# A change to a kernel

A Trainium2 kernel in Tile. Each change is traced through the code before it is run; then its result is given, and at the end why.

## The inputs

From the reference program:

~~~python
D_MODEL = 2048
BATCH = 1
SEQ = 256
DEPTH = 2
CTX_LEN = 256
GRID_W = 64
D_MIX = D_MODEL
HEAD_DIM = 128
ATTN_W = D_MIX // 2
N_HEADS = ATTN_W // HEAD_DIM
N_KV_HEADS = 2
GQA_GROUP = N_HEADS // N_KV_HEADS
KV_W = N_KV_HEADS * HEAD_DIM
POOL_W = D_MIX // 4
POOL_WINDOWS = (2, 4, 8, 16)
POOL_GROUPS = len(POOL_WINDOWS)
POOL_GC = POOL_W // POOL_GROUPS
FOURIER_W = D_MIX - ATTN_W - POOL_W
FOURIER_GROUPS = 4
FOURIER_GC = FOURIER_W // FOURIER_GROUPS
OFF_Q = 0
OFF_K = OFF_Q + ATTN_W
OFF_V = OFF_K + KV_W
OFF_POOL = OFF_V + KV_W
OFF_FOURIER = OFF_POOL + POOL_W
OFF_GATE = OFF_FOURIER + FOURIER_W
IN_W = OFF_GATE + D_MIX
Q_BLOCK = 128
ROPE_THETA = 10000.0
AXIS_ROT = HEAD_DIM // 2
EPS = 1e-6
kernel_name = "hybrid_gqa_pool_fourier_prefix_dit"
_drawn_inputs = setup_inputs
def setup_inputs(seed: int = 0) -> dict:
    key = jax.random.key(seed)
    ks = jax.random.split(key, 20)
    f32 = jnp.float32
    nrm = lambda k, shape: jax.random.normal(k, shape, f32)
    return {
        "x": nrm(ks[0], (BATCH, SEQ, D_MODEL)),
        "c": nrm(ks[1], (BATCH, D_MODEL)),
        "ctx": nrm(ks[2], (BATCH, CTX_LEN, D_MODEL)),
        "c_ctx": nrm(ks[3], (D_MODEL,)),
        "ada_w": nrm(ks[4], (DEPTH, D_MODEL, 3 * D_MODEL)) * (0.5 * D_MODEL ** -0.5),
        "ada_b": nrm(ks[5], (DEPTH, 3 * D_MODEL)) * 0.01,
        "norm_g": 1.0 + 0.02 * nrm(ks[6], (DEPTH, D_MODEL)),
        "w_in": nrm(ks[7], (DEPTH, D_MODEL, IN_W)) * (D_MODEL ** -0.5),
        "q_norm_g": 1.0 + 0.02 * nrm(ks[8], (DEPTH, HEAD_DIM)),
        "k_norm_g": 1.0 + 0.02 * nrm(ks[9], (DEPTH, HEAD_DIM)),
        "pool_w": nrm(ks[10], (DEPTH, POOL_GROUPS, POOL_GC, POOL_GC)) * (POOL_GC ** -0.5),
        "pool_scale": 1.0 + 0.02 * nrm(ks[11], (DEPTH, POOL_W)),
        "fourier_w": nrm(ks[12], (DEPTH, FOURIER_GROUPS, FOURIER_GC, FOURIER_GC)) * (FOURIER_GC ** -0.5),
        "w_out": nrm(ks[13], (DEPTH, D_MIX, D_MODEL)) * (D_MIX ** -0.5),
        "final_norm_g": 1.0 + 0.02 * nrm(ks[14], (D_MODEL,)),
    }
def setup_inputs(seed=0):
    import zlib
    import numpy as np
    out = dict(_drawn_inputs(seed))
    spreads = {}
    factors = {'ctx': 5.366,
     'ada_b': 8.0,
     'norm_g': 8.0,
     'q_norm_g': 8.0,
     'k_norm_g': 8.0,
     'pool_scale': 8.0,
     'final_norm_g': 2.787}
    for name, (base, spread) in spreads.items():
        noise = np.random.default_rng([zlib.crc32(name.encode()), seed]).standard_normal(out[name].shape)
        drawn = base * np.exp(spread * noise) if base else spread * noise
        out[name] = __import__('jax').numpy.asarray(drawn.astype(out[name].dtype))
    for name, factor in factors.items():
        out[name] = (out[name] * factor).astype(out[name].dtype)
    return out
~~~

## The kernel

This version passes the check below. Parts that the changes do not touch are left out, as marked.

~~~python
import math
from contextlib import ExitStack
import numpy as np
import concourse.bacc as bacc
import concourse.bass as bass
import concourse.tile as tile
from concourse import mybir
from concourse._compat import with_exitstack
from concourse.bass_utils import run_bass_kernel_spmd
F32 = mybir.dt.float32
F32R = mybir.dt.float32r
I32 = mybir.dt.int32
BF16 = mybir.dt.bfloat16
AF = mybir.ActivationFunctionType
ALU = mybir.AluOpType
AX = mybir.AxisListType
P = 128
D = 2048
KT = D // P
N = 256
C = 256
T = N + C
NH = 8
EPS = 1e-6
WINDOWS = (2, 4, 8, 16)
AHEAD = 400
ST = 4
KS = 8
ND = (0, 0, 0, 0, 0, 1, 1, 1, 1, 1)
KG = 4
NE = 3
DLOW = -60
LAG_K = 13.0
PFK, QK, Q0 = 2, 1, 1
RATE = 14
LOOK = 42
LATE = 40
WIDE = 3
TJ = 2
T2 = 11
LEAD = 3
LAG_S, LAG_T, LAG_E, LAG_Q = 4.3, 1.4, 5.6, 0.0
GROUPS = (1, 1, 2, 2, 2, 2, 2, 2, 1, 1)
LOW = -400
CHAIN = 200
PRE = 6
FILL = ((1.69, 1.5, 0.55, 1.43, 1.0), (0.04, 1.61, 0.01, 0.66, 0))
VB, VG, VF, VS, VC, VW = 0, 96, 128, 144, 152, 184
@with_exitstack
def backbone(
    ctx: ExitStack,
    tc: tile.TileContext,
    xT: bass.AP,
    vec: bass.AP,
    ada0: bass.AP,
    adar: bass.AP,
    wb: bass.AP,
    wg: bass.AP,
    wo: bass.AP,
    wot: bass.AP,
    fgr: bass.AP,
    wgs: bass.AP,
    gqk: bass.AP,
    pw: bass.AP,
    fw: bass.AP,
    rope: bass.AP,
    band: bass.AP,
    icnt: bass.AP,
    dft0: bass.AP,
    cc: bass.AP,
    ident: bass.AP,
    out: bass.AP,
):
    nc = tc.nc
    V, S, G, PE = nc.vector, nc.scalar, nc.gpsimd, nc.tensor
    const = ctx.enter_context(tc.tile_pool(name="const", bufs=1))
    hp = ctx.enter_context(tc.tile_pool(name="hp", bufs=1))
    ap_ = ctx.enter_context(tc.tile_pool(name="ap", bufs=1))
    wp = ctx.enter_context(tc.tile_pool(name="wp", bufs=3))
    t2p = ctx.enter_context(tc.tile_pool(name="t2p", bufs=T2))
    sp = ctx.enter_context(tc.tile_pool(name="sp", bufs=4))
    mm = ctx.enter_context(tc.tile_pool(name="mm", bufs=4, space=bass.MemoryType.PSUM))
    sm = ctx.enter_context(tc.tile_pool(name="sm", bufs=4, space=bass.MemoryType.PSUM))
    late = {"f4": ctx.enter_context(tc.tile_pool(name="f4p", bufs=4))}
    count = [0]
    def name(s):
        count[0] += 1
        return f"{s}_{count[0]}"
    def t2(s, shape=(P, 512), dt=F32):
        return t2p.tile(list(shape), dt, tag="t2", name=name(s))
    def mmt():
        return mm.tile([P, 512], F32, tag="mm", name=name("mm"))
    def smt():
        return sm.tile([P, 512], F32, tag="sm", name=name("sm"))
    vt = const.tile([P, VW], F32, name="vt")
    nc.sync.dma_start(vt, vec)
    abq = const.tile([P, 2, 2, KT, 2], F32, name="abq")
    xk = [ap_.tile([P, 4, T], F32, tag=f"A{g}", name=f"x0_{g}") for g in range(4)]
    def load_x(g, n):
        for j in range(0, 4, n):
            nc.sync.dma_start(xk[g][:, j : j + n], xT[:, 4 * g + j : 4 * g + j + n])
    idt = const.tile([P, P], F32, name="idt")
    ones = const.tile([P, P], F32, name="ones")
    V.memset(ones, 1.0)
    epst = const.tile([P, 1], F32, name="epst")
    V.memset(epst, EPS)
    acc = const.tile([P, 64, 2, 2], F32, name="acc")
    V.memset(acc, 0.0)
    ab = [const.tile([P, 2, KT, 2], F32, name=f"ab{l}") for l in range(2)]
    gate = [const.tile([P, KT, 2], F32, name=f"gate{l}") for l in range(2)]
    adab = vt[:, VB : VB + 96]
    ng = vt[:, VG : VG + 32]
    fg = vt[:, VF : VF + 16]
    psc = vt[:, VS : VS + 8]
    def silu(dst, src, tmp):
        S.activation(tmp, src, AF.Tanh, scale=0.5)
        V.tensor_scalar(tmp, tmp, 1.0, 0.5, op0=ALU.add, op1=ALU.mult)
        V.tensor_mul(dst, tmp, src)
    def split(src, hi, lo):
        i = S.copy(hi, src)
        V.tensor_sub(lo, src, hi.bitcast(F32))
        return i
    def wpiece(ap, shape):
        with tc.high_priority(offset=ahead[0]):
            raw = wp.tile(list(shape), F32, tag="raw", name=name("raw"))
            nc.sync.dma_start(raw, ap)
            hi = wp.tile(list(shape), F32R, tag="whi", name=name("whi"))
            lo = wp.tile(list(shape), F32R, tag="wlo", name=name("wlo"))
            pace[0] = split(raw, hi, lo)
        return hi, lo
    pace = [None]
    ahead = [0]
    def store_cb(cvk, tp):
        PE.transpose(tp, cvk, idt)
        crow = t2("crow", (32, P))
        S.copy(crow, tp)
        dp = ctx.enter_context(tc.tile_pool(name="dp", bufs=1, space=bass.MemoryType.DRAM))
        cd = dp.tile([32, P], F32, name="cd")
        late["store"] = lambda: nc.sync.dma_start(cd, crow)
        late["cd"] = cd.rearrange("(v k) p -> v (k p)", v=2)
        late["gd"] = dp.tile([KT, P], F32, name="gd")
    def ada_units():
# ... lines 143 to 150 left out
        for seg in segs:
            h = seg[0][1]
            with tc.high_priority(offset=LOW):
                cbt = rp.tile([P, 2, 1024], F32, tag="cbt", bufs=1, name=name("cbt"))
                for v in range(2 if seg[0][0] < 48 else 1):
                    nc.sync.dma_start(cbt[:, v], late["cd"][v, 1024 * h : 1024 * h + 1024].partition_broadcast(P))
            for u, _ in seg:
                with tc.high_priority(offset=LOW):
                    raw = rp.tile([P, 1024], F32, tag="araw", bufs=3, name=name("araw"))
                    d = nc.sync.dma_start(raw, adar[u, h])
                    tc.add_manual_dep(
                        d.ins, pace[0].ins.name, mybir.DependencyInfo(mybir.DependencyClass.Sync, mybir.DependencyReason.DATA)
                    )
                    for v in range(2 if u < 48 else 1):
                        junk = rp.tile([P, 1024], BF16, tag="ajunk", bufs=1, name=name("ajunk"))
# ... lines 166 to 172 left out
    def fill(n=1):
        owed[0] += n
        while owed[0] >= 1 and done[0] < 128:
            owed[0] -= 1
            if next(ada, None) is not None:
                done[0] += 1
    def fill_to(n):
        while done[0] < n:
            fill()
        owed[0] = 0.0
    def ada_cols(dst, u0, b0):
        n = KT
        V.tensor_reduce(dst, acc[:, u0 : u0 + n].rearrange("p u h v -> p u v h"), axis=AX.X, op=ALU.add)
        V.tensor_add(dst, dst, adab[:, b0 : b0 + n].unsqueeze(2).to_broadcast([P, n, 2]))
    def scale_cols(dst, l):
        V.tensor_scalar(dst, dst, 1.0, None, op0=ALU.add)
        V.tensor_mul(dst, dst, ng[:, l * KT : (l + 1) * KT].unsqueeze(2).to_broadcast([P, KT, 2]))
    def rstd_row(ss, r):
        S.activation(r, ss, AF.Sqrt, bias=epst, scale=1.0 / D)
        V.reciprocal(r, r)
        return r
    def rsqrt_small(ss, n, final):
        v = sp.tile([P, n], F32, tag="nv", name=name("nv"))
        V.tensor_scalar(v, ss, 1.0 / P, EPS, op0=ALU.mult, op1=ALU.add)
        y = sp.tile([P, n], F32, tag="ny", name=name("ny"))
        t = sp.tile([P, n], F32, tag="nt", name=name("nt"))
# ... lines 199 to 207 left out
    class H:
        def __init__(self, nt, tag, rot=0):
            self.both = [hp.tile([P, 2, nt], F32R, tag=f"h{(k + rot) % KT}", name=name(tag)) for k in range(KT)]
            self.hi = [t[:, 0] for t in self.both]
            self.lo = [t[:, 1] for t in self.both]
    def make_h(h, k, x, rstd, l, vs=(0, 1)):
        xn = x if vs == (1,) else t2("xn", (P, T))
        al = slice(vs[0] * N, vs[-1] * N + N)
        V.tensor_mul(xn[:, al], x[:, al], rstd[:, al])
        for v in vs:
            c = slice(v * N, v * N + N)
            a1, a0 = ab[l][:, 1, k, v : v + 1], ab[l][:, 0, k, v : v + 1]
            if l == 1:
                S.activation(xn[:, c], xn[:, c], AF.Identity, bias=a0, scale=a1)
            else:
                V.tensor_scalar(xn[:, c], xn[:, c], a1, a0, op0=ALU.mult, op1=ALU.add)
        split(xn[:, al], h.hi[k][:, al], h.lo[k][:, al])
    class Side:
        def __init__(self):
            self.q, self.t = [], 0.0
        def add(self, key, gen, delay, after=None):
            self.q.append([key, gen, self.t + delay, after])
        def step(self, e):
            try:
                cost, lag = next(e[1])
                self.t += cost
                e[2] = self.t + lag
            except StopIteration:
                self.q.remove(e)
        def tick(self, dt):
            self.t += dt
            for e in self.q[:WIDE]:
                if e[2] <= self.t and not any(o[0] == e[3] for o in self.q):
                    self.step(e)
                    return
        def finish(self, key):
            while any(e[0] == key for e in self.q):
                self.step(self.q[0])
    side = Side()
    def b_piece(h, accs, kk, hi, lo, ks=0):
        for tt, a in enumerate(accs):
            c = slice(tt * P, tt * P + P)
            for j in range(2):
                k = 2 * kk + j
                mm3(a, h.hi[k][:, c], h.lo[k][:, c], hi[:, j], lo[:, j], k == ks, k == KT - 1)
                side.tick(0.64)
    def b_chunk(l, ch, h, ntt, nfill, ks=0):
        accs = [mmt() for _ in range(ntt)]
        for kk in range(ks // 2, 8):
            hi, lo = wpiece(wb[l, ch, kk], (P, 2, 512))
            b_piece(h, accs, kk, hi, lo, ks)
            fill(nfill)
        return accs
# ... lines 261 to 277 left out
    def evac_tok(accs, ntt, ncol=512):
        hi, lo = pair8(ntt, (512,))
        with tc.high_priority(offset=AHEAD):
            for tt in range(ntt):
                split(accs[tt], hi[:, tt], lo[:, tt])
        return hi, lo
    def pair8(n, rest):
        q8 = late["q8"]
        if n == 4:
            return [q8.tile([P, n, *rest], F32R, tag="q8", name=name("q8")) for _ in range(2)]
        t = q8.tile([P, 2, n, *rest], F32R, tag="q8", name=name("q8"))
        return t[:, 0], t[:, 1]
    def mm3(o, ah, al, bh, bl, start=True, stop=True):
        PE.matmul(o, ah, bh, start=start, stop=False)
        PE.matmul(o, ah, bl, start=False, stop=False)
        PE.matmul(o, al, bh, start=False, stop=stop)
    def pool_branch(l, u, mixed, off, nst):
# ... lines 295 to 297 left out
        def second(g, zs):
            y = smt()
            PE.matmul(y[:, :nt], pwt[:, g], zs, start=True, stop=True)
            for s in range(nst):
                V.scalar_tensor_tensor(
                    mixed[2][:, g, off + s * N : off + s * N + N], y[:, s * N : s * N + N], psc[:, l * 4 + g : l * 4 + g + 1], it[:, g],
                    op0=ALU.mult, op1=ALU.mult,
                )
        for g in range(4):
            z = smt()
            for s in range(nst):
                for mt in range(2):
                    for i in range(2):
                        PE.matmul(
                            z[:, s * N : s * N + N], u[i][:, 2 * s + mt, g * P : g * P + P], br[g][:, mt],
                            start=mt == 0 and i == 0, stop=mt == 1 and i == 1,
                        )
            zs = t2("z", (P, nt))
            S.copy(zs, z[:, :nt])
            yield 0.43 * nst, 1.0
            if prev:
# ... lines 319 to 322 left out
    def f4(s, shape, dt=F32R):
        return late["f4"].tile(list(shape), dt, tag="f4", name=name(s))
    def fourier_loads(l):
        fwt = t2("fw", (P, 512))
        nc.sync.dma_start(fwt, fw[l])
        cct = t2("cct", (P, 2, P))
        nc.sync.dma_start(cct, cc)
        tabs.update(fw=(fwt, cct))
    def pool_tables(l):
        pwt = t2("pw", (P, 4, P))
        nc.sync.dma_start(pwt, pw[l])
        it = f4("icnt", (P, 4, N), F32)
        nc.sync.dma_start(it, icnt)
        br = []
        for g in range(4):
            bt = t2("band", (P, 2, N))
            nc.sync.dma_start(bt, band[g])
            if g % 2 == 0:
                b2 = f4("bandr", (P, 2, 2, N))
            br.append(b2[:, g % 2])
            S.copy(br[g], bt)
        tabs.update(p=(pwt, it, br))
    def fourier_tables(l):
# ... lines 346 to 348 left out
        dr = wp.tile([P, 2, N], F32, tag="raw", name=name("dft"))
# ... lines 350 to 362 left out
    def fourier_branch(l, u, mixed, off, nst):
# ... lines 364 to 367 left out
        def second(g, z):
# ... lines 369 to 375 left out
            ws = t2("w", (P, nst, H2))
            S.copy(ws, wv)
            d = mixed[3][:, g, off : off + nt].rearrange("p (s n) -> p s n", s=nst)
            S.copy(d[:, :, 0 : H2 + 1 : H2], yv[:, :, 0 : H2 + 1 : H2])
            V.tensor_add(d[:, :, 1:H2], yv[:, :, 1:H2], ws[:, :, 1:])
            V.tensor_sub(d[:, :, H2 + 1 :], yv[:, :, 1:H2], ws[:, :, 1:])
# ... lines 382 to 395 left out
    def rope_tables(l):
# ... lines 397 to 400 left out
        gc = const.tile([P, 2, P], F32, tag="gc", name=name("gc"))
        V.tensor_copy(gc, gt[:, 0:4:2])
        tb_ = []
        for w in range(2):
            tb = const.tile([P, 2, 2, P], F32, tag=f"tab{w}", name=name("tab"))
            for i in range(2):
                V.tensor_mul(tb[:, i], rt[:, i], gt[:, 2 * w + i].unsqueeze(1).to_broadcast([P, 2, P]))
            tb_.append(tb)
        tabs.update(gc=gc, tb=tb_)
    tabs = {}
    def head_rstd(raws, nh, final):
        ss = sp.tile([P, len(raws), nh], F32, tag="ss", name=name("ss"))
        for i, (tt, r) in enumerate(raws):
            sq = t2("sq", (P, nh, P))
            S.activation(sq, r.rearrange("p (h d) -> p h d", d=P), AF.Square)
            V.tensor_reduce(ss[:, i], sq, axis=AX.X, op=ALU.add)
        return rsqrt_small(ss.rearrange("p a b -> p (a b)"), len(raws) * nh, final)
    def rope_one(tt, r, nh, w):
        gc, tb = tabs["gc"], tabs["tb"][w]
# ... lines 420 to 434 left out
    def evac_raw(accs):
        res = []
        with tc.high_priority(offset=AHEAD):
            for tt, a in enumerate(accs):
                r = t2("raw")
                S.copy(r, a)
                res.append((tt, r))
        return res
    def k_prep(kraw, kT):
        yk = head_rstd(kraw, 2, 1.0)
        kos = [rope_one(tt, r, 2, 1) for tt, r in kraw]
        for tt, ko in enumerate(kos):
            for hh in range(2):
                S.activation(ko[:, hh], ko[:, hh], AF.Copy, scale=yk[:, 2 * tt + hh : 2 * tt + hh + 1])
# ... lines 449 to 456 left out
    def q_prep(qraw, qT, rq):
        rq.append(head_rstd(qraw, 4, P ** -0.5))
        for tt, r in qraw:
            qo = rope_one(tt, r, 4, 0)
            yield 0.0, 3.0 if tt == 0 else 1.0
            tp = smt()
            for hh in range(4):
                PE.transpose(tp[:, hh * P : hh * P + P], qo[:, hh], idt)
            c = slice(tt * P, tt * P + P)
            split(tp.rearrange("p (h n) -> p h n", h=4), qT[0][:, :, c], qT[1][:, :, c])
            yield 0.43, 0.0
    def attention(g, qt, qT, rq, kT, vv, mixed, off):
        rq = rq[0]
        kts = range(4) if qt < 2 else range(2, 4)
        k0, nk = kts[0] * P, len(kts) * P
        c = slice(qt * P, qt * P + P)
        ck = slice(k0, k0 + nk)
        cg = slice(g * P, g * P + P)
        ps = []
        nm = sp.tile([P, 3, 4], F32, tag="nm", name=name("nm"))
        for h in range(4):
# ... lines 478 to 487 left out
            S.activation(p[:, :nk], p[:, :nk], AF.Copy, scale=nm[:, 2, h : h + 1])
            ps.append(p)
            yield 0.64 * nk / T, LAG_S if h == 3 else LAG_Q
        o = smt()
        prev = None
        def pv(i, kt, ph, pl):
            mm3(o, vv[0][:, kt, cg], vv[1][:, kt, cg], ph, pl, i == 0, i == len(kts) - 1)
        for i, kt in enumerate(kts):
            tp = smt()
            for h in range(4):
# ... lines 498 to 507 left out
        pv(*prev)
        S.copy(mixed[g][:, :, off + qt * P : off + qt * P + P], o.rearrange("p (h n) -> p h n", h=4))
        yield 0.64, 0.0
    def layer(l, h, xs, chunk0):
# ... lines 512 to 517 left out
        else:
            mixed = xs
        accs, early, part, gpart = chunk0()
        for g in (2, 3) if l == 0 else ():
            mixed[g] = ap_.tile([P, 4, T], F32, tag=f"A{g}", name=name("mix"))
# ... lines 523 to 531 left out
        def gated(m, th):
            mx = mixed[m // 4][:, m % 4, off : off + nt]
            V.scalar_tensor_tensor(mx, mx, 0.5, th, op0=ALU.mult, op1=ALU.mult)
        accs = b_chunk(l, 1, h, ntt, FILL[l][0], KS if l == 0 else 0)
        side.finish("pool")
        side.finish("ft")
        for m, th in eg.items():
            gated(m, th)
        if l == 0:
            with tc.high_priority(offset=AHEAD):
                for tt in range(ntt):
                    V.tensor_add(part[:, tt], part[:, tt], accs[tt])
            accs = [part[:, tt] for tt in range(ntt)]
        u = evac_tok(accs, ntt)
        if l == 0:
            mixed[1] = ap_.tile([P, 4, T], F32, tag="A1", name=name("mix"))
# ... lines 548 to 551 left out
        side.finish("four")
        kT = f4("kh", (P, 2, T)), f4("kl", (P, 2, T))
        vv = f4("vh", (P, 4, 2 * P)), f4("vl", (P, 4, 2 * P))
        kraw = []
        with tc.high_priority(offset=AHEAD):
            for tt, a in enumerate(accs):
                r = t2("kraw", (P, 256))
                S.copy(r, a[:, 0:256])
                kraw.append((tt, r))
                split(a[:, 256:512], vv[0][:, tt], vv[1][:, tt])
        side.add("k", k_prep(kraw, kT), 0.0)
        if l == 0:
# ... lines 564 to 570 left out
            mixed[0] = ap_.tile([P, 4, T], F32, tag="A0", name=name("mix"))
# ... lines 572 to 584 left out
        for m in korder:
            if m not in eg:
                th = gate_evac(a_tile(wg[l, m], h, list(range(KT)), nt, FILL[l][3]), nt)
                if m < 8:
# ... lines 589 to 593 left out
        if l == 0:
            xs = [None] * 4
            for g in (2, 3, 0, 1):
                xs[g] = ap_.tile([P, 4, T], F32, tag=f"A{g}", name=name("x1"))
# ... lines 598 to 603 left out
        rstd = const.tile([P, nt], F32, tag="rstd", name=name("rstd"))
        def finish(k, a, ss_):
# ... lines 606 to 612 left out
            if k == 1:
                dum = sp.tile([P, 1], F32, tag="dum", name=name("dum"))
# ... lines 615 to 618 left out
                def total():
                    ss = smt()[:, : n1 - n0]
                    PE.matmul(ss, ones, accv[:, n0:n1], start=True, stop=False)
                    PE.matmul(ss, ones, sq, start=False, stop=True)
                    rstd_row(ss, rstd[:, n0:n1])
# ... lines 624 to 631 left out
        for s in range(2):
            a = mmt()
            c = slice(s * N, s * N + N)
            for half, (hi, lo) in enumerate(ws):
                for j in range(8):
                    kk = korder[half * 8 + j]
                    mm3(a[:, :N], hi[:, j], lo[:, j], m.hi[kk][:, c], m.lo[kk][:, c], half + j == 0, half * 8 + j == 15)
                    if s == 1 and half == 0 and j == TJ:
                        late["between"](xs, rstd, total)
            total = finish(k, a, (s,))
        def later():
            yield 0.0, 3.0
            total()
            yield 0.4, 0.0
        side.add("ss", later(), 0.0)
        return xs, rstd
    def out_tok(xs, m, korder):
        q8, rp = late["q8"], late["rp"]
        res = [q8.tile([P, D], F32, tag="q8", name=name("res")) for _ in range(2)]
        grow = rp.tile([P, D], F32, tag="cbt", bufs=1, name="grow")
        frow = [rp.tile([P, 1024], F32, tag="araw", bufs=3, name=name("frow")) for _ in range(2)]
        for i, f in enumerate(frow):
            nc.sync.dma_start(f, fgr[0, 1024 * i : 1024 * i + 1024].partition_broadcast(P))
        gp = smt()
        gc = sp.tile([P, KT], F32, tag="gcol", bufs=1, name="gcol")
        V.tensor_copy(gc, gate[1][:, :, 0])
        PE.transpose(gp[:KT, :P], gc, idt)
        gr = t2("gr", (KT, P))
        S.copy(gr, gp[:KT, :P])
        nc.sync.dma_start(late["gd"], gr)
        nc.sync.dma_start(grow, late["gd"].rearrange("k p -> (k p)").partition_broadcast(P))
        dum = sp.tile([P, 1], F32, tag="dum", name=name("dum"))
        S.activation(dum, epst, AF.Sqrt)
        def turn():
            for g in range(4):
                for tt in range(2):
                    tp = smt()
                    for j in range(4):
                        PE.transpose(tp[:, j * P : j * P + P], xs[g][:, j, tt * P : tt * P + P], idt)
                    S.copy(res[tt][:, 512 * g : 512 * g + 512], tp)
                    yield 0.43, 1.0
        side.add("turn", turn(), 2.0)
        rt = [sp.tile([P, 2], F32, tag=f"rt{tt}", bufs=1, name=f"rt{tt}") for tt in range(2)]
        ss = [sp.tile([P, 4], F32, tag=f"ssq{tt}", bufs=1, name=f"ssq{tt}") for tt in range(2)]
        def rows(a, tt, kk, hi, lo):
            c = slice(tt * P, tt * P + P)
            for j in range(2):
                k = korder[2 * kk + j]
                mm3(a, m.hi[k][:, c], m.lo[k][:, c], hi[:, j], lo[:, j], 2 * kk + j == 0, 2 * kk + j == KT - 1)
                side.tick(0.64)
        def evac(a, ch, tt):
            c = slice(512 * ch, 512 * ch + 512)
            x = res[tt][:, c]
            f = frow[ch // 2][:, 512 * (ch % 2) : 512 * (ch % 2) + 512]
            t = t2("og")
            V.tensor_mul(t, a, grow[:, c])
            V.tensor_add(x, x, t)
            sq = t2("sq")
            if ch < 3:
                S.activation(sq, x, AF.Square, accum_out=ss[tt][:, ch : ch + 1])
                V.tensor_mul(x, x, f)
                if ch == 2:
                    r = rt[tt]
                    V.tensor_reduce(r[:, 0:1], ss[tt][:, :3], axis=AX.X, op=ALU.add)
                    V.tensor_scalar(r[:, 0:1], r[:, 0:1], 1.0 / D, EPS, op0=ALU.mult, op1=ALU.add)
                return
            r = rt[tt]
            V.scalar_tensor_tensor(sq, x, 1.0, x, op0=ALU.mult, op1=ALU.mult, accum_out=ss[tt][:, 3:4])
            S.activation(r[:, 1:2], ss[tt][:, 3:4], AF.Sqrt, bias=r[:, 0:1], scale=1.0 / D)
            V.reciprocal(r[:, 1:2], r[:, 1:2])
            for q in (0, 3, 1, 2):
                cq_ = slice(512 * q, 512 * q + 512)
                o = res[tt][:, cq_]
                if q == 3:
                    V.scalar_tensor_tensor(o, o, r[:, 1:2], f, op0=ALU.mult, op1=ALU.mult)
                elif q == 2:
                    V.tensor_scalar(o, o, r[:, 1:2], None, op0=ALU.mult)
                else:
                    S.activation(o, o, AF.Copy, scale=r[:, 1:2])
                (nc.sync if q > 1 else nc.scalar).dma_start(out[tt, :, cq_], o)
        for ch in range(3):
            accs = [mmt() for _ in range(2)]
            for kk in range(8):
                hi, lo = wpiece(wot[ch, kk], (P, 2, 512))
                for tt in range(2):
                    rows(accs[tt], tt, kk, hi, lo)
            if ch == 0:
                side.finish("turn")
            for tt in range(2):
                evac(accs[tt], ch, tt)
        accs = [mmt() for _ in range(2)]
        ws = []
        for i in range(8 + LEAD):
            if i < 8:
                if i % 5 < 2:
                    with tc.high_priority(offset=ahead[0]):
                        raw = wp.tile([P, 2, 512], F32, tag="raw", name=name("raw"))
                        nc.sync.dma_start(raw, wot[3, i])
                        hi, lo = f4("whi", (P, 2, 512)), f4("wlo", (P, 2, 512))
                        split(raw, hi, lo)
                    ws.append((hi, lo))
                else:
                    ws.append(wpiece(wot[3, i], (P, 2, 512)))
                rows(accs[0], 0, i, *ws[i])
            if i == 7:
                evac(accs[0], 3, 0)
            if i >= LEAD:
                rows(accs[1], 1, i - LEAD, *ws[i - LEAD])
        evac(accs[1], 3, 1)
    def gate_evac(a, nt):
        with tc.high_priority(offset=AHEAD):
            th = t2("th", (P, nt))
            g = a[:, :nt]
            if nt == N:
                g = t2("gs", (P, N))
                S.copy(g, a[:, N:])
                V.tensor_add(g, g, a[:, :N])
            S.activation(th, g, AF.Tanh, scale=0.5)
            V.scalar_tensor_tensor(th, th, 1.0, g, op0=ALU.add, op1=ALU.mult)
        return th
    for g in range(4):
        load_x(g, 2 if g < 3 else 1)
    cq = [f4("cq", (P, 2, 512), F32) for _ in range(2)]
    h0 = H(T, "h")
    def startup():
        st = tc.tile_pool(name="st", bufs=ST)
        with st as st:
            cs = st.tile([P, KT, 32], F32, tag="cs", bufs=1, name="cs")
            V.memset(cs, 0.0)
            ctmp = st.tile([P, 2 * KT], F32, tag="ctmp", bufs=1, name="ctmp")
            cv = vt[:, VC : VC + 2 * KT]
            S.activation(ctmp, cv, AF.Tanh, scale=0.5)
            dum = sp.tile([P, 1], F32, tag="dum", name="dum0")
            root = S.activation(dum, ctmp[:, 0:1], AF.Sqrt, bias=epst, scale=0.0)
            V.tensor_scalar(ctmp, ctmp, 1.0, 0.5, op0=ALU.add, op1=ALU.mult)
            V.tensor_mul(cs[:, :, 0:2], ctmp.rearrange("p (k v) -> p k v", v=2), cv.rearrange("p (k v) -> p k v", v=2))
            cvk = st.tile([P, 2, KT], F32, tag="cvk", bufs=1, name="cvk")
            V.tensor_copy(cvk, cs[:, :, 0:2].rearrange("p k v -> p v k"))
            rstd = const.tile([P, T], F32, tag="rstd", name="rstd0")
            ss = [smt(), mmt()]
            def stats(g):
                q = [t2("sq") for _ in range(4)]
                for j in range(4):
                    x = xk[g][:, j]
                    if j == 3:
                        V.tensor_mul(q[j], x, x)
                    else:
                        i = S.activation(q[j], x, AF.Square)
                        if g == 0 and j == 0:
                            tc.add_manual_dep(
                                i.ins, root.ins.name, mybir.DependencyInfo(mybir.DependencyClass.NoSync, mybir.DependencyReason.DATA)
                            )
                    if j % 2:
                        V.tensor_add(q[j - 1], q[j - 1], q[j])
                pairs = [(o, c, j) for o, c in zip(ss, halves) for j in (0, 2)]
                for o, c, j in pairs if g == 3 else sorted(pairs, key=lambda e: e[2]):
                    PE.matmul(o[:, :N], ones, q[j][:, c], start=g == 0 and j == 0, stop=g == 3 and j == 2)
            halves = [slice(v * N, v * N + N) for v in range(2)]
            def norm():
                stats(3)
                for o, c in zip(ss, halves):
                    S.activation(rstd[:, c], o[:, :N], AF.Sqrt, bias=epst, scale=1.0 / D)
                for c in halves:
                    V.reciprocal(rstd[:, c], rstd[:, c])
                V.tensor_scalar(adab[:, KT : 2 * KT], adab[:, KT : 2 * KT], 1.0, None, op0=ALU.add)
            first = [mmt() for _ in range(4)]
            early = {}
            gfirst = [smt() for _ in range(NE)]
            accs = []
            part = ap_.tile([P, 4, T], F32, tag="A1", name="part")
            gpart = ap_.tile([P, 4, T], F32, tag="A0", name="gpart")
            backlog, jobs = [], []
            def rows(ready, ch, bs, k, i, b, s0, s1):
                for t, a in enumerate(bs):
                    c = slice(t * P, t * P + P)
                    for n_, (x_, w_) in enumerate(((h0.hi[k], b[0]), (h0.hi[k], b[1]), (h0.lo[k], b[0]))):
                        backlog.append((ready, a, x_[:, c], w_[:, i], s0 and n_ == 0, s1 and n_ == 2))
            def pick(ap, w, k0, n):
                return wpiece(ap[k0 // 2, :, k0 % 2 : k0 % 2 + n], (P, n, w))
            def main(ready, ch, k0, n):
                if ch == 0 and k0 == 0:
                    accs.extend(mmt() for _ in range(4))
                b = pick(wb[0, ch], 512, k0, n)
                for i in range(n):
                    k = k0 + i
                    rows(ready, ch, accs if ch == 0 else first, k, i, b, k == 0, k == (KT if ch == 0 else KS) - 1)
            def gates(ready, w, k0, n):
                if w == 1 and k0 == 0:
                    early.update({8 + i: smt() for i in range(NE)})
                e = pick(wgs[w], NE * P, k0, n)
                for i in range(n):
                    k = k0 + i
                    for t in range(NE):
                        c = slice(t * P, t * P + P)
                        o = early[8 + t] if w else gfirst[t]
                        for n_, (x_, w_) in enumerate(((h0.hi[k], e[0]), (h0.lo[k], e[0]), (h0.hi[k], e[1]))):
                            backlog.append((ready, o, w_[:, i, c], x_, k == 0 and n_ == 0, k == (KT if w else KG) - 1 and n_ == 2))
            def save(dst, src):
                for t, a in enumerate(src):
                    S.copy(dst[:, t], a)
            def work(n):
                while n > 0 and (backlog or jobs):
                    while jobs and len(backlog) < LOOK and not any(b[1] is o for b in backlog for o in jobs[0][0]):
                        _, f, *a = jobs.pop(0)
                        f(*a)
                    if not backlog or backlog[0][0] > now[0]:
                        return
                    _, o, lt, r, s0, s1 = backlog.pop(0)
                    PE.matmul(o, lt, r, start=s0, stop=s1)
                    if s1 and o is first[-1]:
                        save(part, first)
                    if s1 and o is gfirst[-1]:
                        save(gpart, gfirst)
                    n -= 1
            now = [0]
            def queue(ready, k0, gs):
                for f, kl in ((main, KS), (gates, KG)):
                    jobs.append(((), f, ready, (k0 < kl) == (f is main), k0, gs))
                for f, kl in ((main, KS), (gates, KG)):
                    if k0 + gs == kl:
                        for k in range(0, kl, 2):
                            jobs.append((first if f is main else gfirst, f, ready, f is gates, k, 2))
            k0 = 0
            start = [sum(GROUPS[:j]) * P * 4096 for j in range(len(GROUPS))]
            def dvec(j):
                gs, k0, n = GROUPS[j], sum(GROUPS[:j]), P * GROUPS[j] * 1024
                for e in range(ND[j]):
                    if ND[j - 1] < ND[j] and not used[e]:
                        used[e] = True
                        for v in range(2):
                            nc.sync.dma_start(cq[e][:, v], late["cd"][v, 1536 - 512 * e : 2048 - 512 * e].partition_broadcast(P))
                    raw = st.tile([P, 2 * gs, 512], F32, tag="a0", name=name("a0"))
                    pi = start[j] + (3 - e) * n
                    nc.sync.dma_start(raw, ada0[pi : pi + n].rearrange("(p b r) -> p b r", b=2 * gs, r=512))
                    with tc.high_priority(offset=DLOW):
                        for q in range(2 * gs):
                            for v in range(2):
                                V.scalar_tensor_tensor(
                                    t2("junk") if v == 0 else raw[:, q], raw[:, q], 1.0, cq[e][:, v], op0=ALU.mult, op1=ALU.mult,
                                    accum_out=abq[:, e, q // gs, k0 + q % gs, v : v + 1],
                                )
            used = [False, False]
            def piece(j, kk):
                n, w_ = P * GROUPS[j] * 1024, 256 * GROUPS[j]
                raw = st.tile([P, 4, w_], F32, tag="a0", name=name("a0"))
                pi = start[j] + kk * n
                nc.sync.dma_start(raw, ada0[pi : pi + n].rearrange("(p k n) -> p k n", k=4, n=w_))
                return raw
            def ada_part(a, raw, kk, first_, last, w_):
                for i in range(4):
                    PE.matmul(
                        a[32 * i : 32 * i + 32, :w_], cs[:, 4 * kk + i], raw[:, i], start=first_, stop=last, tile_position=(0, 32 * i)
                    )
            def warm(n):
                for _ in range(n):
                    PE.matmul(gfirst[0][:, :P], ones, ones, start=True, stop=True)
            with tc.manual_schedule(engines={mybir.EngineType.PE}):
                warm(10)
                for g in range(3):
                    stats(g)
                norm()
                for j, gs in enumerate(GROUPS):
                    a = smt()
                    w_ = 256 * gs
                    npc = 4 - ND[j]
                    raws = []
                    for kk in range(npc):
                        if j == 1 and kk == 3:
                            late["store"]()
                        if kk == npc - 1 and j + 1 < len(GROUPS):
                            dvec(j + 1)
                        raws.append(piece(j, kk))
                        now[0] = 4 * j + kk + 4 - npc
                        if kk + 4 - npc == (PFK if j else 3):
                            queue(4 * j + 4 + (QK if j else Q0), k0, gs)
                        if j == 0 and kk == 3:
                            nc.sync.dma_start(idt, ident)
                        ada_part(a, raws[kk], kk, kk == 0, kk == npc - 1, w_)
                        if j == 0 and kk < 3:
                            warm(2)
                        if j == 1 and kk < 2:
                            warm(3 - 2 * kk)
                        work(RATE * gs // 2)
                    with tc.high_priority(offset=CHAIN if j == 0 else 0):
                        ev = t2("ev")
                        S.copy(ev[:, :w_], a[:, :w_])
                        if j:
                            work(4)
                        else:
                            warm(3)
                        for q in range(2 * gs):
                            PE.transpose(a[:, q * P : q * P + P], ev[:, q * P : q * P + P], idt)
                        if j:
                            work(4)
                        else:
                            store_cb(cvk, a[:32, 2 * P : 3 * P])
                            warm(2)
                        red = sp.tile([P, 2, gs, 2], F32, tag="red", name=name("red"))
                        V.tensor_reduce(
                            red.rearrange("p w k v -> p (w k) v"), a[:, :w_].rearrange("p (q g r) -> p q r g", g=4, r=32)[:, :, 0:2, :],
                            axis=AX.X, op=ALU.add,
                        )
                        dst = ab[0][:, :, k0 : k0 + gs]
                        bias = adab[:, : 2 * KT].rearrange("p (w k) -> p w k", w=2)[:, :, k0 : k0 + gs]
                        for e in range(ND[j]):
                            V.tensor_add(red, red, abq[:, e, :, k0 : k0 + gs])
                        V.tensor_add(dst, red, bias.unsqueeze(3).to_broadcast([P, 2, gs, 2]))
                        V.tensor_mul(dst[:, 1], dst[:, 1], ng[:, k0 : k0 + gs].unsqueeze(2).to_broadcast([P, gs, 2]))
                        for i in range(gs):
                            k = k0 + i
                            for vs in ((0,), (1,)) if k == 0 else ((0, 1),):
                                make_h(h0, k, xk[k // 4][:, k % 4], rstd, 0, vs)
                    k0 += gs
                now[0] = 10 ** 6
                work(LATE)
                pool_tables(0)
                fourier_loads(0)
                work(10 ** 6)
                rope_tables(0)
        late["q8"] = ctx.enter_context(tc.tile_pool(name="q8p", bufs=2))
        late["rp"] = ctx.enter_context(tc.tile_pool(name="rp", bufs=2))
        fill(PRE)
        return accs, early, part, gpart
    def between(xs, rstd, total):
        fill_to(96)
        ada_cols(ab[1][:, 0], 16, 48)
        ada_cols(ab[1][:, 1], 32, 64)
        scale_cols(ab[1][:, 1], 1)
        late["h1"] = h1 = H(T, "h")
        total()
        for k in range(KT):
            make_h(h1, k, xs[k // 4][:, k % 4], rstd, 1, (0,))
    late["between"] = between
    xs, rstd = layer(0, h0, None, startup)
    h1 = late["h1"]
    x1, rstd1 = xs, rstd
    def make_ctx():
        for k in (8, 9, 10, 11, 12, 13, 14, 15, 0, 1, 2, 3, 4, 5, 6, 7):
            make_h(h1, k, x1[k // 4][:, k % 4], rstd1, 1, (1,))
            if k in (11, 15):
                yield
    late["make_ctx"] = make_ctx
    layer(1, h1, xs, lambda: (b_chunk(1, 0, h1, 2, 0), {}, None, None))
def _order():
    h = N // 2
    return np.concatenate([np.arange(h + 1), N - np.arange(1, h)])
def _tables():
    f8 = np.float64
    t = _order()
    band = np.zeros((4, P, 2, N), np.float32)
    icnt = np.zeros((P, 4, N), np.float32)
    for gi, win in enumerate(WINDOWS):
        lo = np.clip(t - win // 2, 0, N - 1)
        hi = np.clip(t + (win - win // 2) - 1, 0, N - 1)
        cnt = hi - lo + 1
        m = ((t[:, None] >= lo[None]) & (t[:, None] <= hi[None])).astype(np.float32)
        m[np.arange(N), np.arange(N)] -= cnt
        band[gi] = m.reshape(2, P, N).transpose(1, 0, 2)
        icnt[:, gi] = (1.0 / cnt)[None]
    ang = 2 * np.pi * (np.outer(t, t) % N) / N
    d = np.concatenate([np.cos(ang), np.sin(ang)], 1).astype(np.float32)
    dft = d.reshape(2, P, 512).transpose(1, 0, 2)
    dft0 = np.concatenate([dft[:, :, : N // 2 + 1], dft[:, :, N + 1 : N + N // 2]], 2)
    e = np.arange(P)
    an = 2 * np.pi * (np.outer(e, e) % P) / P
    cc = np.stack([np.cos(an), -np.sin(an)], 1).astype(np.float32)
    f4 = np.float32
    inv = (f4(10000.0) ** (-np.arange(0, 64, 2, dtype=f4) / f4(64))).astype(f4)
    row = (t // 64).astype(f4)
    col = (t % 64).astype(f4)
    ag = np.stack([row[:, None] * inv, col[:, None] * inv], 1).astype(f8)
    c4 = np.stack([np.cos(ag), np.cos(ag)], 2).reshape(N, P)
    s4 = np.stack([-np.sin(ag), np.sin(ag)], 2).reshape(N, P)
    rope = np.stack([c4, s4]).astype(f4).reshape(2, 2, P, P).transpose(2, 0, 1, 3)
    return dict(rope=rope, band=band, icnt=icnt, dft0=dft0, cc=cc, ident=np.eye(P, dtype=f4))
def _layout(x, c, ctx, c_ctx, ada_w, ada_b, norm_g, w_in, q_norm_g, k_norm_g, pool_w, pool_scale, fourier_w, w_out, final_norm_g):
    x, c, ctx, c_ctx, ada_w, ada_b, norm_g, w_in, q_norm_g, k_norm_g, pool_w, pool_scale, fourier_w, w_out, final_norm_g = (
        np.asarray(a) for a in (x, c, ctx, c_ctx, ada_w, ada_b, norm_g, w_in, q_norm_g, k_norm_g, pool_w, pool_scale, fourier_w, w_out, final_norm_g)
    )
    def cols(a):
        return a.reshape(-1, P).T
    t = {}
    t["xT"] = np.concatenate([x[0][_order()], ctx[0][_order()]], 0).T.reshape(KT, P, T).transpose(1, 0, 2)
    cv = np.stack([c[0], c_ctx], 0)
    t["vec"] = np.concatenate(
        [cols(ada_b), cols(norm_g), cols(final_norm_g), cols(pool_scale), cv.reshape(2, KT, P).transpose(2, 1, 0).reshape(P, 2 * KT)], 1
    )
    ps, k0 = [], 0
    for gs, nd in zip(GROUPS, ND):
        c = slice(k0 * P, (k0 + gs) * P)
        a0 = np.concatenate([ada_w[0, :, :D][:, c], ada_w[0, :, D : 2 * D][:, c]], 1)
        for q in range(4):
            w = a0[512 * q : 512 * q + 512]
            ps.append((w.reshape(512, 2 * gs, P).transpose(2, 1, 0) if q >= 4 - nd else w.reshape(4, P, 256 * gs).transpose(1, 0, 2)).reshape(-1))
        k0 += gs
    t["ada0"] = np.concatenate(ps, 0)
    ar = np.concatenate([ada_w[0, :, 2 * D :], ada_w[1]], 1)
    t["adar"] = ar.reshape(2, 1024, 64, P).transpose(2, 0, 3, 1)
    wb = np.concatenate([w_in[:, :, 1536:2560], w_in[:, :, 1024:1536], w_in[:, :, 0:1024]], 2)
    t["wb"] = wb.reshape(2, 8, 2, P, 5, 512).transpose(0, 4, 1, 3, 2, 5)
    t["wg"] = w_in[:, :, 2560:].reshape(2, 2, 8, P, KT, P).transpose(0, 4, 1, 3, 2, 5)
    t["wgs"] = np.stack([w_in[0, :, o : o + 384].reshape(8, 2, P, 384).transpose(0, 2, 1, 3) for o in (3968, 3584)])
    wo = np.concatenate([w_out[:, 1024:], w_out[:, :1024]], 1)
    t["wo"] = wo[0].reshape(2, 8, P, KT, P).transpose(3, 0, 2, 1, 4)
    t["wot"] = wo[1].reshape(8, 2, P, 4, 512).transpose(3, 0, 2, 1, 4)
    t["fgr"] = final_norm_g.reshape(1, D)
    def sw(g):
        return g.reshape(2, 2, 2, 32)[:, :, ::-1].reshape(2, P)
    gq = np.stack([q_norm_g, sw(q_norm_g), k_norm_g, sw(k_norm_g)], 1)
    t["gqk"] = np.broadcast_to(gq[:, None], (2, P, 4, P))
    t["pw"] = pool_w.transpose(0, 2, 1, 3)
    t["fw"] = fourier_w.transpose(0, 2, 1, 3).reshape(2, P, 512)
    t.update(_tables())
    return {n: np.ascontiguousarray(a) for n, a in t.items()}
_NAMES = ["xT", "vec", "ada0", "adar", "wb", "wg", "wo", "wot", "fgr", "wgs", "gqk", "pw", "fw", "rope", "band", "icnt", "dft0", "cc", "ident"]
def _result(y):
    return np.ascontiguousarray(y.reshape(N, D)[np.argsort(_order())]).reshape(1, N, D)
def kernel(**inputs):
# ... lines 1050 to 1052 left out
    for n in _NAMES:
        a = arrays[n]
        feeds[f"in_{n}"] = a
        args[n] = nc.dram_tensor(f"in_{n}", a.shape, mybir.dt.from_np(a.dtype), kind="ExternalInput").ap()
    args["out"] = nc.dram_tensor("out_0", (2, P, D), F32, kind="ExternalOutput").ap()
# ... lines 1058 to 1062 left out
~~~

## The check

Each version is built for the chip and then run in the instruction-level simulator with its race detector on. The run must end, and the outputs must be finite and agree with the reference within bounds. A version can fail by a data race, a semaphore race, a deadlock, NaN or inf, wrong values, a read of memory that it has not written, or a refusal by the build. The simulator fills memory that was never written with NaN and refuses most reads of bytes that still belong to an earlier tile. Tile gives a tile its slot at its first write; tiles of one tag take their slots in the order in which the code first writes them, while other ready work may be reordered; a deadlock over slots is found when the kernel is built. The race detector takes semaphore waits and drains, with what follows from them, as order. Queue order serves between TensorE's matmuls and transposes, except in the row-tile case below; on another engine it does not order a compute instruction's write after an earlier compute instruction's read, whatever the distance. It also counts as data races, when nothing orders them, two engines on one PSUM bank and 32-partition quadrant, reads included; two matmuls from different row tiles of one tiling mode into one bank and quadrant; and two Pool instructions in which different Q7 cores both read or both write the same 16 partitions, the cores being counted from each operand's start partition. A wait on an engine's compute instruction covers its earlier compute instructions. Most reads of SBUF or PSUM bytes last written under another tensor's name are refused, padding included.

## Change 1, to the kernel above

~~~diff
--- before.py
+++ after.py
@@ -25,7 +25,7 @@
 WINDOWS = (2, 4, 8, 16)
 AHEAD = 400
 ST = 4
-KS = 8
+KS = 4
 ND = (0, 0, 0, 0, 0, 1, 1, 1, 1, 1)
 KG = 4
 NE = 3
~~~

### Trace

1. One hunk: `KS = 8` becomes `KS = 4`. It alters the `stop` index for `first` in `main`, the `(k0 < kl)` choice and the replay `range(0, kl, 2)` in `queue`, the moment of `save(part, first)`, and the `ks` given to `b_chunk(l, 1, ...)` in layer 0. It touches the PSUM tag "mm" (4 slots), the SBUF tag "A1" (1 slot), and wpiece tags by count only. No shape changes.

2. Does the contraction stay complete? The cumulative `GROUPS` ends are 1, 2, 4, 6, 8, 10, 12, 14, 15, 16. `k0 + gs == kl` is therefore met at j=2 for main as well. `first` takes k=0..3 with start at 0 and stop at 3. The later chunk runs `range(ks // 2, 8)`, kk=2..7, and starts at `k == ks`, which is k=4 at kk=2, j=0. Adding `part` gives k=0..15 once each. Chunk 0 replays k=0 and k=2 with n=2 and goes on from k0=4. The arithmetic closes.

3. Is the mm handover ordered in the code? The mm tiles are `ss[1]`, `first[0..3]`, then `accs[0..3]`, over 4 slots. `ss[1]` is read before any group's make_h, so `first[3]` can take its slot. The replay job carries `first` as its guard, so it enters the backlog only when no `first` entry is left there. By then `if s1 and o is first[-1]: save(part, first)` has been traced. Each accs tile needs a slot that `first` gives up only after its copy in `save`. So accs depends on `save(part)`.

4. Where does `save(part)` write? `part = ap_.tile([P, 4, T], F32, tag="A1", name="part")`, in `ap_` with `bufs=1`. The earlier A1 tile is `xk[1]`, holding x for k=4..7. Its readers are `stats(1)` and `make_h(h0, k, xk[k // 4][:, k % 4], ...)` for k=4..7, which come in groups j=3 (k=4,5) and j=4 (k=6,7). A release depends on all accessors, later-traced ones included. So the copy into `part` waits for make_h of k=7. `gpart` on A0 replaces `xk[0]`, read for k=0..3 through j=2, and closes.

5. When does PE reach the first accs matmul? Ready values are 4j+5: 5, 9, 13, 17 for j=0..3. Each k puts 4·3=12 main rows and 3·3=9 gate rows into the backlog.
 - j=1 (now 4..7): `work(7)` at 5, 6, 7 issues j=0's 21 rows. The two `work(4)` calls return, as the next rows have ready 9.
 - j=2 (now 8..11): 14 at now 9 and 7 at now 10 finish j=1's 21 rows. The next are ready at 13.
 - j=3 (now 12..15): now 13 issues 14, now 14 another 14. The 24th of j=2's rows is the stop of `first[3]`, so `save(part, first)` is traced here. Now 15 issues 14 more, reaching 42 = 24 + 18, which ends gfirst too.
 The replay job for main k=0 has ready 13 and enters once `first` has left the backlog. The first `work(4)` after `S.copy(ev...)` in j=3 therefore issues accs[0] matmuls.

6. What lies behind that matmul on PE? The stream is under `tc.manual_schedule(engines={mybir.EngineType.PE})`, so its order is the code's. After that `work(4)` come j=3's `PE.transpose(a[:, ...], ev...)`, and then all of j=4's `ada_part` calls and transposes. These feed `red`, then `ab[0]` for k=4..7, then make_h of k=4..7.

7. Does the cycle close? accs[0] needs an mm slot. With `ss[1]` in slot 0 and `first[0..2]` in slots 1..3, `first[3]` is in slot 0, so all four are held by `first`. Freeing any one needs its copy into `part`. That needs A1, which needs make_h k=4..7 done. They need PE transposes of j=3 and j=4, queued behind accs[0]. Could ScalarE or VectorE reordering help? It cannot: make_h's scale and bias come through those transposes, and PE order is fixed. Nor does `high_priority` alter a slot dependency. The cycle holds on every schedule.

8. Would KS = 8 meet the same cycle? There the stop is at k=7, whose h0 tile comes from the last make_h reader of `xk[1]`, so A1 is freed by work already ahead. This confirms that the tag choice is tied to KS.

9. Remaining places: `b_chunk` takes two more wpiece trips over rotating wp slots, each piece consumed in order, and that closes. The omitted lines of layer do not enter this cycle, which lies inside `startup`.

10. Forecast: no data is overwritten early, since the slot wait protects `xk[1]`. That same wait makes a circular dependency among A1, the mm slots and the fixed PE order, met while the kernel is being built. A deadlock comes first.

Verdict before the run: it deadlocks (chance of passing: 3 in 100).

### Result

The version deadlocked.

~~~text
DeadlockException: Deadlock detected!
Tile part_151 (needed by I-499, InstTensorCopy from kernel.py::831) is waiting for a slot of tag 'A1' of pool 'ap' (bufs=1); all of that tag's slots are held by x0_1_86.
Tile mm_92_503 (needed by I-548, InstMatmult from kernel.py::840) is waiting for a slot of tag 'mm' of pool 'mm' (bufs=4); all of that tag's slots are held by mm_21_144, mm_22_145, mm_23_146, mm_24_147.
Tile whi_117_617 (needed by I-619, InstTensorCopy from kernel.py::120) is waiting for a slot of tag 'whi' of pool 'wp' (bufs=3); all of that tag's slots are held by whi_100_516, whi_108_564, whi_97_509.
Tile raw_138_750 (needed by I-751, InstDMACopy from kernel.py::126) is waiting for a slot of tag 'raw' of pool 'wp' (bufs=3); all of that tag's slots are held by raw_116_615, raw_120_645, raw_130_699.
Tile a0_137_731 (needed by I-732, InstDMACopy from kernel.py::878) is waiting for a slot of tag 'a0' of pool 'st' (bufs=4); all of that tag's slots are held by a0_114_586, a0_115_606, a0_119_632, a0_128_674.
If the tiles on a line above must be live at the same time, raise bufs= for their tag or give some of them another tag.
  line 1058, in kernel: with tile.TileContext(nc) as tc:
~~~

## Trying a fix

Step 7 found it: part_151 (I-499) waits for A1 under x0_1_86, and mm_92_503 (I-548) waits for the mm slots of mm_21_144 to mm_24_147. A repair must trace the main replay behind group 4's transposes; the whi, raw and a0 lines are likely downstream.

~~~diff
--- before.py
+++ after.py
@@ -845,4 +845,5 @@
                     n -= 1
             now = [0]
+            free = 4 * next(j for j in range(len(GROUPS)) if sum(GROUPS[:j]) >= 8)
             def queue(ready, k0, gs):
                 for f, kl in ((main, KS), (gates, KG)):
@@ -850,6 +851,7 @@
                 for f, kl in ((main, KS), (gates, KG)):
                     if k0 + gs == kl:
-                        for k in range(0, kl, 2):
-                            jobs.append((first if f is main else gfirst, f, ready, f is gates, k, 2))
+                            for k in range(0, kl, 2):
+                                at = max(ready, free) if f is main else ready
+                                jobs.append((first if f is main else gfirst, f, at, f is gates, k, 2))
             k0 = 0
             start = [sum(GROUPS[:j]) * P * 4096 for j in range(len(GROUPS))]
~~~

The value free is 20: group 4 ends at now 19 and group 5 starts at 21, so every accs matmul follows the transposes that make_h of k=4 to 7 needs. A1 then drains into part, and the mm slots follow. KS stays 4 and no space is added. The FIFO backlog also holds gate rows longer, so more rows reach the tail; a hidden wait over wp or t2 slots is the remaining risk. Chance of passing: 87 in 100.

The patched version passed the check.

The run confirms that holding the replay until `free` (20) removes the slot cycle; the patched version was not run on a chip. It cures the fault, but `backlog` is first in, first out, so the gate rows behind the replay wait too, though they need not: they write `early` tiles of tag "sm", and none of them is issued during group 4. The later main rows write the same `accs` tiles as the replay and have to wait with it. "A repair must trace the main replay behind group 4's transposes" is false: a `part` tile whose slot is free would serve.

## Why change 1 failed

The deciding rule comes from the code's slot counts and its hand-fixed PE order: a tile's first write waits for the last reader of the tile in its slot, and no PE instruction needed by that reader may stand behind one that waits for the write. With `KS = 8` the stop at k=7 itself needs make_h of k=7, so the accs matmuls were queued after the PE work that frees `xk[1]`.

On a chip. The build stops while the instructions are being ordered, so no program exists and nothing reaches a chip.

The trace in hindsight. The forecast was right. Step 7 decided it, joining the A1 wait of step 4 to the PE order of steps 5 and 6. The message confirms the slot holders; the PE order is read from the code. It lists no A0 wait, which agrees with step 4 on gpart. The trace used no left-out line for the cycle. The patched version keeps `KS = 4` and both tags, and moves only the moment at which the replay's rows and those behind them are issued.

To carry over. When a change moves an accumulation's stop earlier, check that the tile receiving its copy has a slot whose last reader does not depend on work queued behind the next user of those PSUM slots, in a stream whose order is fixed by hand.
